# A change to a kernel

A Trainium2 kernel in raw Bass. Each change is traced through the code before it is run; then its result is given, and at the end why.

## The inputs

From the reference program:

~~~python
D_MODEL = 1024
BATCH = 1
SEQ = 512
DEPTH = 2
CTX_LEN = 256
GRID_W = 64
POOL_WINDOWS = (2, 4, 8, 16)
POOL_GROUPS = len(POOL_WINDOWS)
POOL_GROUP_DIM = D_MODEL // 8
POOL_DIM = POOL_GROUPS * POOL_GROUP_DIM
MLA_HEADS = 8
QK_NOPE = 64
QK_ROPE = 32
V_DIM = 64
Q_LORA = D_MODEL // 4
KV_LORA = D_MODEL // 8
QK_DIM = QK_NOPE + QK_ROPE
KV_OFF = POOL_DIM + Q_LORA
MIX_IN = POOL_DIM + Q_LORA + KV_LORA + QK_ROPE
MIX_OUT = POOL_DIM + MLA_HEADS * V_DIM
ROPE_THETA = 10000.0
Q_BLOCK = 128
CONV_WIDTH = 31
N_EXPERTS = 16
EXPERT_FF = D_MODEL
CAPACITY_FACTOR = 2
EPS = 1e-6
N_EVEN = (DEPTH + 1) // 2
N_ODD = DEPTH // 2
kernel_name = "hybrid_pool_mla_conformer_ecmoe_dit"
_drawn_inputs = setup_inputs
def setup_inputs(seed: int = 0) -> dict:
    key = jax.random.key(seed)
    ks = jax.random.split(key, 32)
    nrm = lambda k, shape, s: jax.random.normal(k, shape, jnp.float32) * s
    D, L = D_MODEL, DEPTH
    return {
        "x": nrm(ks[0], (BATCH, SEQ, D), 1.0),
        "c": nrm(ks[1], (BATCH, D), 1.0),
        "ctx": nrm(ks[2], (BATCH, CTX_LEN, D), 1.0),
        "c_ctx": nrm(ks[3], (D,), 1.0),
        "ada_w": nrm(ks[4], (L, D, 6 * D), 0.5 * D ** -0.5),
        "ada_b": nrm(ks[5], (L, 6 * D), 0.02),
        "norm1_g": 1.0 + nrm(ks[6], (L, D), 0.02),
        "norm2_g": 1.0 + nrm(ks[7], (L, D), 0.02),
        "mix_w_in": nrm(ks[8], (N_EVEN, D, MIX_IN), D ** -0.5),
        "pool_w": nrm(ks[9], (N_EVEN, POOL_GROUPS, POOL_GROUP_DIM, POOL_GROUP_DIM), POOL_GROUP_DIM ** -0.5),
        "pool_scale": 1.0 + nrm(ks[10], (N_EVEN, POOL_DIM), 0.1),
        "q_norm_g": 1.0 + nrm(ks[11], (N_EVEN, Q_LORA), 0.02),
        "kv_norm_g": 1.0 + nrm(ks[12], (N_EVEN, KV_LORA), 0.02),
        "w_uq": nrm(ks[13], (N_EVEN, Q_LORA, MLA_HEADS * QK_DIM), Q_LORA ** -0.5),
        "w_ukv": nrm(ks[14], (N_EVEN, KV_LORA, MLA_HEADS * (QK_NOPE + V_DIM)), KV_LORA ** -0.5),
        "mix_w_out": nrm(ks[15], (N_EVEN, MIX_OUT, D), MIX_OUT ** -0.5),
        "conv_w_pw1": nrm(ks[16], (N_ODD, D, 2 * D), D ** -0.5),
        "conv_b_pw1": nrm(ks[17], (N_ODD, 2 * D), 0.02),
        "conv_w_dw": nrm(ks[18], (N_ODD, CONV_WIDTH, D), CONV_WIDTH ** -0.5),
        "conv_b_dw": nrm(ks[19], (N_ODD, D), 0.02),
        "conv_ln_g": 1.0 + nrm(ks[20], (N_ODD, D), 0.02),
        "conv_ln_b": nrm(ks[21], (N_ODD, D), 0.02),
        "conv_w_pw2": nrm(ks[22], (N_ODD, D, D), D ** -0.5),
        "conv_b_pw2": nrm(ks[23], (N_ODD, D), 0.02),
        "router_w": nrm(ks[24], (L, D, N_EXPERTS), D ** -0.5),
        "exp_wg": nrm(ks[25], (L, N_EXPERTS, D, EXPERT_FF), D ** -0.5),
        "exp_wu": nrm(ks[26], (L, N_EXPERTS, D, EXPERT_FF), D ** -0.5),
        "exp_wd": nrm(ks[27], (L, N_EXPERTS, EXPERT_FF, D), EXPERT_FF ** -0.5),
        "final_g": 1.0 + nrm(ks[28], (D,), 0.02),
    }
def setup_inputs(seed=0):
    import zlib
    import numpy as np
    out = dict(_drawn_inputs(seed))
    spreads = {}
    factors = {'ctx': 6.266,
     'c_ctx': 2.984,
     'norm1_g': 8.0,
     'norm2_g': 6.322,
     'q_norm_g': 8.0,
     'kv_norm_g': 8.0,
     'conv_b_pw1': 28.027,
     'conv_b_dw': 26.583,
     'conv_ln_g': 37.239,
     'conv_ln_b': 53.746,
     'conv_b_pw2': 28.82,
     'final_g': 7.479}
    for name, (base, spread) in spreads.items():
        noise = np.random.default_rng([zlib.crc32(name.encode()), seed]).standard_normal(out[name].shape)
        drawn = base * np.exp(spread * noise) if base else spread * noise
        out[name] = __import__('jax').numpy.asarray(drawn.astype(out[name].dtype))
    for name, factor in factors.items():
        out[name] = (out[name] * factor).astype(out[name].dtype)
    return out
~~~

## The kernel

This version passes the check below. Parts that the changes do not touch are left out, as marked.

~~~python
import concourse.bass as bass
import numpy as np
from concourse import mybir
from contextlib import ExitStack
D = 1024
N = 512
NCTX = 256
T = N // 128
CT = NCTX // 128
KT = T + CT
K8 = D // 128
HEADS = 8
# ... lines 13 to 15 left out
QK = NOPE + ROPE
# ... lines 17 to 29 left out
EXPERTS = 16
PAIRS = EXPERTS // 2
# ... lines 32 to 34 left out
SLOTS = 6
SLOT_WORDS = 4096
NB = 6
VEC_ROWS = 2 * K8 + 4 + 2 + 1
WINDOWS = ((0, 98), (98, 98), (196, 98), (294, 75), (369, 98), (467, 45))
# ... lines 40 to 42 left out
def window_tiles(w):
    first, size = WINDOWS[w]
# ... lines 45 to 58 left out
FREQS = 64
# ... lines 60 to 62 left out
def conv_tables():
# ... lines 64 to 69 left out
        last = np.cos(angle * ((at[:, None] * nyquist) % 128))
        return even, odd, last
    def packed(at):
        even, odd, last = waves(at)
        return even, np.where(freq == 0, last, odd)
    tab = np.zeros((128, TAB_WORDS))
    for i, (w, t) in enumerate(WINDOW_PARTS):
        first, size = WINDOWS[w]
# ... lines 78 to 111 left out
def product_and_route(kind):
    first = "V" if kind == "pw2" else "S"
    o = [(kind, (0, 0), "V"), (kind, (0, 1), "V")]
    if kind == "mix":
        o += conditioning(3)
    for t in range(1, T):
        o += [(kind, (t, 0), "V")]
        if t == 1:
            o += [("hT", (0, 0), first), ("shift", (), "V")]
        if t == T - 1:
            o += [("affT", (0,), "S")]
        o += [("hT", (t - 1, 1), "V")]
        if t == T - 1:
            o += conditioning(HOLES[kind == "pw2"])
        o += [("score", (t - 1,), "S"), ("hT", (t, 0), "S"), ("logit", (t - 1,), "V")]
        o += [(kind, (t, 1), "V")]
    o += [("hT", (T - 1, 1), "V"), ("score", (T - 1,), "S"), ("logit", (T - 1,), "V"), ("affT", (1,), "V")]
    return o + [("slotT", (), "V")]
def mix_items():
    return product_and_route("mix")
def conv_items():
    def pair(kind, i):
        return [(kind, (i, 0), "V"), (kind, (i, 1), "V")]
    def turn(t):
        return [("h1T", (t, 0), "V"), ("h1T", (t, 1), "S")]
    def swish(w):
        return [("lnT", (w, 0), "S"), ("lnT", (w, 1), "S")]
# ... lines 139 to 147 stand in the diff
        g, a = glu(t, 0)
        o += [g] + conditioning(MIDDLE[t - 1]) + pair("fwd", t - 1) + [a] + pair("inv", t - 1)
        g, a = glu(t, 1)
        o += [g, a] + swish(t - 1)
    g, a = glu(3, 0)
    o += [g] + conditioning(MIDDLE[2]) + pair("fwd", 2) + [a] + pair("inv", 2)
# ... lines 154 to 161 stand in the diff
PLACES = {(n >= IN_L1, kind, args): n for n, (kind, args, _) in enumerate(ITEMS)}
def place(layer, kind, *args):
    return PLACES[(layer == 1, kind, args)]
def banks():
    out, owner = {}, {}
    def take(n, bank):
        out[n] = bank, owner.get(bank)
        owner[bank] = n
    turn = list(range(NB + 1))
    for n, item in enumerate(L0):
        if item[:2] in FIRST_HALVES:
            turn.remove(2 + FIRST_HALVES[item[:2]])
        if item[0] == "zpool":
            take(n, 2 + item[1][0])
            turn.append(2 + item[1][0])
        elif item[:2] == ("xT", (K8 - 1,)):
            out[n] = 7, None
        else:
            take(n, turn[0])
            turn.append(turn.pop(0))
# ... lines 182 to 188 stand in the diff
    return BANKS[n]
def drains(engine, through):
    return sum(e == engine for _, _, e in ITEMS[:through + 1])
PLACED = SLOTS + 3
SPARE = {n: n % PLACED - SLOTS for n in range(12 * (PAIRS - 1)) if n % PLACED >= SLOTS}
LAST_SPARED = max(SPARE)
SPARE_WORK = 3
SPARE_ONCE = 5
# ... lines 197 to 202 stand in the diff
         + [("moe0", n) for n in range(12 * PAIRS) if n not in SPARED]
         + [("pw1", q) for q in range(4)] + [("mid", 0), ("mid", 1)] + [("pw2", 0), ("pw2", 1)]
         + [("hole", 2), ("hole", 3)]
         + [("moe1", n) for n in range(12 * PAIRS) if n not in SPARED])
GRANULE = {name: g for g, name in enumerate(ORDER)}
G_MIXIN, G_MIXOUT, G_PW1, G_PW2 = (GRANULE[(name, 0)] for name in ("mixin", "mixout", "pw1", "pw2"))
MOE_GRANULES = 12 * PAIRS
def by_quarters(j, q):
    return (j == 0 and q < 2) or j == PAIRS - 1
# ... lines 212 to 218 stand in the diff
        return place(0, "ada", i)
    if name == "pw1":
        return place(1, ("pwg", "pwa")[i % 2], T - 1, i // 2)
    return {"mixin": place(0, "zlat", T - 1), "mixout": place(0, "mix", T - 1, i),
            "pw2": place(1, "pw2", T - 1, i)}[name]
class Chain:
    def __init__(self, eng, sem):
        self.eng, self.sem, self.n = eng, sem, 0
    def __call__(self, ins):
        self.n += 1
        ins.then_inc(self.sem, 1)
        self.eng.wait_ge(self.sem, self.n)
def build(nc, x_in, c_in, ctx_in, cctx_in, ada_w, ada_b, norm1_g, norm2_g, mix_w_in, pool_w, pool_scale,
# ... lines 232 to 238 left out
    with stack:
        def sb(name, shape):
            return stack.enter_context(nc.sbuf_tensor(name, shape, fp32))
        def sem(name):
            return stack.enter_context(nc.semaphore(name))
        ring = sb("ring", [128, SLOTS, SLOT_WORDS])
        x = sb("x", [128, T, D])
        xn = sb("xn", [128, T, D])
        hT = sb("hT", [128, K8, N])
        ident = sb("ident", [128, 128])[:, :]
# ... lines 249 to 255 left out
        amp = sb("amp", [128, 2, 2, 2, K8])
# ... lines 257 to 262 left out
        g1_row = sb("g1_row", [128, D])
# ... lines 264 to 269 left out
        rstd = sb("rstd", [128, 22])
# ... lines 271 to 331 left out
        xsT = cut(K8, 128)
        hot = cut(N)
        y_rows = cut(D)
# ... lines 335 to 380 left out
        xs_rows = xn[:, 0, :]
# ... lines 382 to 384 left out
        PS = stack.enter_context(nc.psum_tensor("PS", [128, 8, N], fp32))
        first_bias_in = sem("first_bias_in")
        edges_in, pads_set, pooled = map(sem, ("edges_in", "pads_set", "pooled"))
        pool_rows_in, router_in, early_sum, mix_sum, mid_sum, hole_sum = map(
            sem, ("pool_rows_in", "router_in", "early_sum", "mix_sum", "mid_sum", "hole_sum"))
        cond_in, consts_in, params_in, small_in, attn_w_in = map(
            sem, ("cond_in", "consts_in", "params_in", "small_in", "attn_w_in"))
        x_arrived = [sem(f"x_arrived{t}") for t in range(T)]
        ctx_arrived = [sem(f"ctx_arrived{t}") for t in range(CT)]
        modulated_v, modulated_s = sem("modulated_v"), sem("modulated_s")
        slot_in = [sem(f"slot_in{q}") for q in range(SLOTS)]
        spare_in = [sem(f"spare_in{i}") for i in range(5)]
        moe_used = sem("moe_used")
        ones_set, cond_ready, filled, drained_v, drained_s = map(
            sem, ("ones_set", "cond_ready", "filled", "drained_v", "drained_s"))
        drained = {"V": drained_v, "S": drained_s}
        v_chain, p_chain = sem("v_chain"), sem("p_chain")
        ssq_ready, rstd_ready, xn_ready = map(sem, ("ssq_ready", "rstd_ready", "xn_ready"))
        cols_ready, gates_saved, g1_in, g2_in = map(sem, ("cols_ready", "gates_saved", "g1_in", "g2_in"))
        late_filled, late_rows, late_turned, late_summed, late_added, section_summed = map(
            sem, ("late_filled", "late_rows", "late_turned", "late_summed", "late_added", "section_summed"))
        lat_ssq_ready, lat_rstd_ready = sem("lat_ssq_ready"), sem("lat_rstd_ready")
        q_staged, k_staged, v_staged, q_projected, k_projected, q_nope_done, k_nope_done, q_rope_done = map(
            sem, ("q_staged", "k_staged", "v_staged", "q_projected", "k_projected", "q_nope_done", "k_nope_done",
                  "q_rope_done"))
        max_step, scores_ready, bias_ready, exp_done, recip_done, exp_scaled, pT_ready, pT_drained, o_ready, o_done = map(
            sem, ("max_step", "scores_ready", "bias_ready", "exp_done", "recip_done", "exp_scaled", "pT_ready",
                  "pT_drained", "o_ready", "o_done"))
        odd_keys_set = sem("odd_keys_set")
        aff_exp_done, aff_ready, slots_ready = map(sem, ("aff_exp_done", "aff_ready", "slots_ready"))
        shift_ready, ranked = sem("shift_ready"), sem("ranked")
# ... lines 416 to 421 stand in the diff
                  "scat_added"))
        tables_in, sig_done, ln_stats_done, ln_rstd_done, ln_ready, bias_in, bias_added = map(
            sem, ("tables_in", "sig_done", "ln_stats_done", "ln_rstd_done", "ln_ready", "bias_in", "bias_added"))
        final_in, out_ready, out_done = sem("final_in"), sem("out_ready"), sem("out_done")
        block = stack.enter_context(nc.Block())
        NORM = {("n1", 0): 0, "ctx": 4, ("n2", 0): 6, ("n1", 1): 10, ("n2", 1): 14, "final": 18}
# ... lines 428 to 433 left out
        def half_column(rows, k):
            at = D // 2 * (k // 4)
            return rows[:, at + k % 4:at + D // 2:4]
        def slot(g):
            return ring[:, g % SLOTS, :]
        @block.sync
        def _(sp):
            for t in range(T):
                sp.dma_start(x[:, t, :], x_in[0, t * 128:(t + 1) * 128, :]).then_inc(x_arrived[t], 16)
                if t == 0:
                    sp.dma_start(ident, small_tab[:, 0:128]).then_inc(consts_in, 16)
            def slot_free(g):
                before = g - SLOTS
                while ORDER[before][0] == "none":
                    before -= SLOTS
                if ORDER[before][0] == "moe0":
                    sp.wait_ge(moe_used, ORDER[before][1] + 1)
                elif ORDER[before][0] == "moe1":
                    sp.wait_ge(moe_used, MOE_GRANULES + ORDER[before][1] + 1)
                elif ORDER[before][0] == "late":
                    sp.wait_ge(late_filled, 2 * LATE)
                elif ORDER[before][0] == "mid":
                    sp.wait_ge(mid_sum, K8 * (len(MIDDLE) - 1) + K8 // 2 * (ORDER[before][1] + 1))
                elif ORDER[before][0] == "hole":
                    sp.wait_ge(hole_sum, K8 // 2 * (ORDER[before][1] + 1))
                elif ORDER[before] in (("ada", 4), ("ada", 5)):
                    sp.wait_ge(early_sum, K8 // 2 * (ORDER[before][1] - 3))
                elif ORDER[before] in (("ada", 6), ("ada", 7)):
                    sp.wait_ge(mix_sum, K8 // 2 * (ORDER[before][1] - 5))
                else:
                    sp.wait_ge(filled, last_use(before) + 1)
            def load(g, parts):
                if g >= SLOTS:
                    slot_free(g)
                for dst, src in parts:
                    sp.dma_start(dst, src).then_inc(slot_in[g % SLOTS], 16)
            def load_rows(g, section, b):
                l, at = divmod(section, SECTIONS // 2)
                rows = ada_w[l, :, :].rearrange("(p h k) n -> h p k n", h=2, k=4)
# ... lines 473 to 481 left out
            def load_router(l):
                rows = router_w[l, :, :].rearrange("(h p i) e -> h p i e", h=2, i=4)
# ... lines 484 to 523 left out
            for b in range(2):
                slot_free(G_LATE + b)
                sp.dma_start(late_slot(b), ada_blocks(0)[EARLY, b, :, :, :]).then_inc(slot_in[(G_LATE + b) % SLOTS], 16)
            def load_granule(l, j, q, dst, arrived):
# ... lines 528 to 533 left out
                rows = src[j, :, q % 2, q // 2 % 2, :]
                if not isinstance(dst, tuple):
                    sp.dma_start(dst, rows).then_inc(arrived, 16)
                    return
                width = 4 * D // len(dst)
                for i, part in enumerate(dst):
                    sp.dma_start(part, rows[:, i * width:(i + 1) * width]).then_inc(arrived, 16)
            def spare_free(l, i):
                if i in (0, 2, 3) and l == 0:
                    sp.wait_ge(o_done, HEADS)
                elif i == 0:
                    sp.wait_ge(drained_v, drains("V", place(1, "inv", len(WINDOWS) - 1, 1)))
                elif i == 1:
                    sp.wait_ge(filled, place(l, "score", T - 1) + 1)
                elif i in (2, 3):
                    sp.wait_ge(filled, place(1, "lnT", len(WINDOWS) - 1, 1) + 1)
                else:
# ... lines 551 to 560 stand in the diff
            def load_experts(l):
                for n in FIRST_LOADS[l]:
                    if n in (SPARE_WORK, SPARE_ONCE):
                        i = 3 + (n == SPARE_ONCE)
                        spare_free(l, i)
# ... lines 566 to 571 left out
                for n in range(len(FIRST_LOADS[l]), MOE_GRANULES):
                    if n == G2_BEFORE:
                        sp.wait_ge(moe_used, MOE_GRANULES * l + SPARE_ONCE + 1)
                        sp.wait_ge(gates_saved, 16 * (2 + 2 * l))
                        sp.dma_start(g2_row[:, :], gates_dram[l][1].unsqueeze(0).to_broadcast([128, D])).then_inc(g2_in, 16)
                    if n in SPARE:
                        sp.wait_ge(moe_used, MOE_GRANULES * l + n - PLACED + 1)
# ... lines 579 to 581 left out
            for i in range(1, LATE):
                l, at = divmod(EARLY + i, SECTIONS // 2)
                for b in range(2):
                    sp.wait_ge(late_filled, 2 * i + b - 1)
                    sp.dma_start(late_slot(b), ada_blocks(l)[at, b, :, :, :])\
                      .then_inc(slot_in[(G_LATE + b) % SLOTS], 16)
# ... lines 588 to 595 left out
            sp.wait_ge(moe_used, LAST_SPARED + 1)
# ... lines 597 to 606 left out
            def load_middle(i, b):
                rows = ada_w[1, :, :].rearrange("(p h k) n -> h p k n", h=2, k=4)
                at = (MIDDLE[i] - SECTIONS // 2) * D
                sp.dma_start(slot(G_MID + b).rearrange("p (k n) -> p k n", k=4), rows[b, :, :, at:at + D])\
                  .then_inc(slot_in[(G_MID + b) % SLOTS], 16)
# ... lines 612 to 637 left out
        def _(pe):
            def wait_granule(g):
                pe.wait_ge(slot_in[g % SLOTS], arrivals(g))
            def transpose(o, i, rows=128):
                return nc.tensor.transpose(o, i, ident[0:rows, 0:rows])
# ... lines 643 to 656 left out
            def pool_half(g):
                n = place(0, "zpool", g)
                bank, before = bank_of(n)
# ... lines 660 to 693 left out
            def window_back(w, h, p, bank):
                size = WINDOWS[w][1]
                rows = slice(FREQS * h, FREQS * (h + 1))
# ... lines 697 to 702 left out
            def fill(n):
                l = n >= IN_L1
                kind, args, _ = ITEMS[n]
                bank, before = bank_of(n)
# ... lines 707 to 786 left out
                elif kind in ("hT", "h1T"):
# ... lines 788 to 792 left out
                    rows = x if kind == "hT" else xn
# ... lines 794 to 842 left out
                    pe.wait_ge(drained_v, drains("V", place(1, "pwa", tiles[-1], 1)))
# ... lines 844 to 881 left out
            S = [PS[:, 2 * b:2 * b + 2, :].rearrange("p a b -> p (a b)") for b in range(2)]
# ... lines 883 to 910 left out
            def turn(h, qt):
                pe.wait_ge(exp_scaled, 4 * h + qt + 1)
                if not (isinstance(h, int) and h == 0 and qt == 0):
                    pe.wait_ge(pT_drained, 4 * h + qt)
                for k in range(KT):
                    last = transpose(PT[:, k * 128:(k + 1) * 128], exps[:, qt % 2, k * 128:(k + 1) * 128])
                last.then_inc(pT_ready, 1)
# ... lines 918 to 985 left out
            for n in range(len(L0), IN_L1):
                if ITEMS[n][0] == "score" and ITEMS[n][1][0] < T - 1:
                    first_part(n)
                fill(n)
            def turn_rows(l, j):
                g = j + PAIRS * l
                pe.wait_ge(rows_in, 16 * (PAIRS * l + j + 1))
                for k in range(K8):
                    last = transpose(PS[:, k // 4, (k % 4) * 128:(k % 4 + 1) * 128], half_column(xs_rows, k))
                    if k % 4 == 3:
                        last.then_inc(xs_filled, 1)
            def arrived(l, j, q):
                if 12 * j + q == SPARE_WORK:
                    pe.wait_ge(spare_in[3], 16 * (l + 1))
                    rows = spare_work
                elif 12 * j + q == SPARE_ONCE:
                    pe.wait_ge(spare_in[4], 16 * len(spare_once) * (l + 1))
                    return list(spare_once)
                elif 12 * j + q in SPARE:
                    i = SPARE[12 * j + q]
                    turns = sum(at == i for at in SPARE.values())
                    pe.wait_ge(spare_in[i], (16, 16, 32)[i] * (turns * l + (12 * j + q) // PLACED + 1))
                    if i == 2:
                        return [part[:, k * D:(k + 1) * D] for part in spare_parts for k in range(2)]
                    rows = spare[i]
                else:
                    n = GRANULE[(f"moe{l}", 12 * j + q)]
                    wait_granule(n)
                    rows = slot(n)
                return [rows[:, i * D:(i + 1) * D] for i in range(4)]
            def one_row(k, w, lhs, bank):
                for half in range(2):
                    for e in range(2):
                        last = nc.tensor.matmul(PS[64 * e:64 * e + 64, bank + half, :],
                                                lhs[:, k, 64 * e:64 * e + 64],
# ... lines 1021 to 1039 stand in the diff
                        if scattering is not None and kk % 2 and q + kk // 2 < 6:
                            scatter_part(scattering, q + kk // 2)
# ... lines 1042 to 1061 stand in the diff
                    pe.wait_ge(silu_done, 2 * g + 2)
                    turn_rows(l, j + 1)
                if not first:
                    scatter_part(g - 1, 6)
                for k in range(K8):
                    if k % 4 == 0:
                        pe.wait_ge(act_done, 2 * g + k // 4 + 1)
                    last = transpose(PS[:, 2 + k // 4, (k % 4) * 128:(k % 4 + 1) * 128], half_column(act, k))
                    if k % 4 == 3:
                        last.then_inc(aT_filled, 1)
                if not first:
# ... lines 1073 to 1084 stand in the diff
                for j in range(PAIRS):
# ... lines 1086 to 1092 stand in the diff
            drained_through(len(ITEMS) - 1)
            mixture(1)
# ... lines 1095 to 1100 stand in the diff
                act_e.wait_ge(xn_ready, NORM[("n2", l)] + t + 1)
                act_e.dma_start(xn_dram[l][t * 128:(t + 1) * 128, :], xn[:, t % 2, :]).then_inc(xn_saved[t % 2], 16)
            def save_gate(l, s):
                act_e.dma_start(channels(gates_dram[l][s // 3]), halves(cols[:, l, s, 0, :])).then_inc(gates_saved, 16)
            def load_gate(l, saved):
                act_e.wait_ge(gates_saved, 16 * saved)
                act_e.dma_start(g1_row[:, :], gates_dram[l][0].unsqueeze(0).to_broadcast([128, D])).then_inc(g1_in, 16)
            def drain(n):
# ... lines 1109 to 1111 left out
                if engine == "S":
                    act_e.wait_ge(filled, n + 1)
                    if drains("S", n - 1):
                        act_e.wait_ge(drained_s, drains("S", n - 1))
                if kind == "zlat":
                    t = args[0]
                    act_e.wait_ge(filled, n + 1)
# ... lines 1119 to 1142 left out
                if kind == "pwg":
# ... lines 1144 to 1146 left out
                    sc.activation(sig, sig, ACT.Sigmoid).then_inc(sig_done, 1)
# ... lines 1148 to 1214 left out
                elif kind == "lnT":
                    w, i = args
                    first, size = WINDOWS[w]
# ... lines 1218 to 1236 left out
            S = [PS[:, 2 * b:2 * b + 2, :].rearrange("p a b -> p (a b)") for b in range(2)]
            def queries(h):
# ... lines 1239 to 1241 left out
                sc.activation(qT[0:NOPE, :], PS[0:NOPE, 7, :], ACT.Copy).then_inc(q_nope_done, 1)
# ... lines 1243 to 1255 left out
            def late_rows_out(h, b):
                act_e.wait_ge(late_filled, 2 * h + b + 1)
                sc.activation(ada_rows[:, b, :], PS[:, 7, :], ACT.Copy).then_inc(late_rows, 1)
# ... lines 1259 to 1280 left out
            sc.activation(kT_odd[64:128, :], kT[64:128, :], ACT.Copy).then_inc(odd_keys_set, 1)
# ... lines 1282 to 1286 left out
                    load_gate(0, 1)
            output(HEADS // 2 - 1, 1)
            act_e.wait_ge(late_added, LATE)
            save_gate(0, 5)
            for n in range(len(L0), IN_L1):
                drain(n)
            def gathered(l, g):
                act_e.wait_ge(xs_filled, g * 2 + 2)
                for i in range(4):
# ... lines 1296 to 1301 stand in the diff
                act_e.wait_ge(moe_used, g * 12 + 4)
                for half in range(2):
                    sc.activation(act[:, half * N:(half + 1) * N], PS[:, half, :], ACT.Silu).then_inc(silu_done, 1)
                act_e.wait_ge(aT_filled, g * 2 + 2)
                sc.activation(actT[:, 4:8, :].rearrange("p a b -> p (a b)"), PS[:, 3, :], ACT.Copy)\
                  .then_inc(aT_drained_s, 1)
                if more:
                    gathered(l, g + 1)
            def mixture(l):
                gathered(l, PAIRS * l)
                with act_e.Fori(0, PAIRS - 1, 1) as j:
                    pair(l, j, True)
                pair(l, PAIRS - 1, False)
            mixture(0)
# ... lines 1316 to 1327 stand in the diff
            chain = Chain(dve, v_chain)
            def normalise(m, dst, src):
                dve.wait_ge(rstd_ready, m + 1)
                v.tensor_scalar(dst, src, rstd[:, m:m + 1], None, ALU.mult).then_inc(xn_ready, 1)
            def amplitude(l, norm, samples=1):
                for i in range(samples):
                    last = v.scalar_tensor_tensor(amp[:, l, norm, i, :], cols[:, l, 3 * norm + 1, i, :], 1.0,
                                                  ng[:, l, norm, :], ALU.add, ALU.mult)
                return last
# ... lines 1337 to 1363 left out
            def choose(l):
                dve.wait_ge(drained_s, drains("S", place(l, "affT", 0)))
# ... lines 1366 to 1382 left out
                far, take, to = far_token[0:EXPERTS, :], take_far[0:EXPERTS, :], token_row[0:EXPERTS, :]
# ... lines 1384 to 1431 left out
            def window_means(g):
# ... lines 1433 to 1441 left out
                while step < width:
                    length -= step
                    to = partial[:, (step.bit_length() + 1) % 2, 0:length]
# ... lines 1445 to 1475 left out
            def drain(n):
# ... lines 1477 to 1563 left out
                elif kind == "logit":
# ... lines 1565 to 1576 left out
                    normalise(m, xn[:, t % 2, :], x[:, t, :])
                    return
                elif kind == "slotT":
                    v.tensor_copy(token_at[:, :], B[:, 0:PAIRS])
                    v.tensor_copy(token_col, B[:, 0:PAIRS])
                    v.tensor_copy(gate_col, B[:, PAIRS:2 * PAIRS]).then_inc(drained_v, 1)
                    return
                elif kind == "pwg":
                    t, c = args
                    last = v.tensor_tensor(ada_rows[:, c, :], B, pw1_rows[:, 1, c * N:(c + 1) * N], ALU.add)
                elif kind == "pwa":
                    t, c = args
                    u = xn[:, t, c * N:(c + 1) * N]
                    chain(v.tensor_tensor(u, B, pw1_rows[:, 0, c * N:(c + 1) * N], ALU.add))
                    dve.wait_ge(sig_done, 2 * t + c + 1)
                    last = v.tensor_tensor(u, u, ada_rows[:, c, :], ALU.mult)
                elif kind == "fwd":
                    w, p = args
                    if p == 0 and w:
                        dve.wait_ge(filled, place(1, "inv", w - 1, 1) + 1)
                    elif p == 0:
                        dve.wait_ge(drained_s, drains("S", place(1, "spec", 2)))
# ... lines 1599 to 1604 left out
                elif kind == "inv":
                    w, h = args
                    size = WINDOWS[w][1]
                    if w >= 2:
                        dve.wait_ge(filled, place(1, "lnT", w - 2, 1) + 1)
# ... lines 1610 to 1634 left out
            for n in range(len(L0)):
                drain(n)
# ... lines 1637 to 1640 left out
            S = [PS[:, 2 * b:2 * b + 2, :].rearrange("p a b -> p (a b)") for b in range(2)]
# ... lines 1642 to 1659 left out
            def head(h, first, more, late):
                for qt in range(T):
                    if late and qt == 3:
                        dve.wait_ge(late_turned, 2 * h + 1)
                        section_sum(h + EARLY, 0, PS[:, 7, :]).then_inc(late_summed, 1)
# ... lines 1665 to 1672 left out
                    if late and qt == 3:
                        dve.wait_ge(late_turned, 2 * h + 2)
                        section_sum(h + EARLY, 1, PS[:, 7, :]).then_inc(section_summed, 1)
# ... lines 1676 to 1696 left out
            dve.wait_ge(late_added, LATE)
            chain(amplitude(0, 1))
            for n in range(len(L0), IN_L1):
                drain(n)
                if ITEMS[n][:2] in HOLE_SUMMED:
                    hole_terms(0, *HOLE_SUMMED[ITEMS[n][:2]])
            def gathered(l, g):
                dve.wait_ge(xs_filled, g * 2 + 1)
# ... lines 1705 to 1710 stand in the diff
                    dve.wait_ge(scat_filled, g * 8 + i + 1)
# ... lines 1712 to 1723 stand in the diff
                    scattered(g - 1, range(6))
                dve.wait_ge(moe_used, g * 12 + 8)
                for half in range(2):
                    dve.wait_ge(silu_done, g * 2 + half + 1)
                    part = act[:, half * N:(half + 1) * N]
                    v.tensor_tensor(part, part, PS[:, 2 + half, :], ALU.mult).then_inc(act_done, 1)
                if not first:
                    scattered(g - 1, (6,))
                dve.wait_ge(aT_filled, g * 2 + 1)
                v.tensor_copy(actT[:, 0:4, :].rearrange("p a b -> p (a b)"), PS[:, 2, :]).then_inc(aT_drained_v, 1)
                if more:
                    gathered(l, g + 1)
                if not first:
                    scattered(g - 1, (7,))
                if first:
# ... lines 1739 to 1746 stand in the diff
                if not more:
                    scattered_last(l)
            def mixture(l):
                gathered(l, PAIRS * l)
                pair(l, 0, True, True)
                with dve.Fori(1, PAIRS - 1, 1) as j:
                    pair(l, j, False, True)
# ... lines 1754 to 1762 stand in the diff
                if ITEMS[n][:2] in HOLE_SUMMED:
                    hole_terms(1, *HOLE_SUMMED[ITEMS[n][:2]])
            dve.wait_ge(drained_v, drains("V", len(ITEMS) - 1))
            mixture(1)
            dve.wait_ge(final_in, 16)
# ... lines 1768 to 1774 stand in the diff
            p = nc.gpsimd
            chain = Chain(pool, p_chain)
            def reciprocal_root(m):
                pool.wait_ge(ssq_ready, m + 1)
                chain(p.tensor_scalar(ms[:, m:m + 1], ssq[:, m:m + 1], 1.0 / D, EPS, ALU.mult, ALU.add))
                p.tensor_tensor(rstd[:, m:m + 1], ms[:, m:m + 1], minus_half[:, :], ALU.pow).then_inc(rstd_ready, 1)
# ... lines 1781 to 1783 left out
            pool.wait_ge(filled, place(0, "cT", K8 // 2 - 1) + 1)
# ... lines 1785 to 1796 left out
            def stage_queries(h):
# ... lines 1798 to 1800 left out
                for half in range(2):
                    for axis in range(2):
                        to = QK + axis * 16 + half * 8
# ... lines 1804 to 1864 left out
def tables():
# ... lines 1866 to 1872 left out
    inv = (1.0 / (10000.0 ** (np.arange(0, 16, 2, dtype=np.float32) / 16))).astype(np.float32)
# ... lines 1874 to 1899 left out
    arrays, args = {}, []
# ... lines 1901 to 1907 left out
~~~

## The check

Each version is built for the chip and then run in the instruction-level simulator with its race detector on. The run must end, and the outputs must be finite and agree with the reference within bounds. A version can fail by a data race, a semaphore race, a deadlock, NaN or inf, wrong values, a read of memory that it has not written, or a refusal by the build. The simulator fills memory that was never written with NaN and refuses most reads of bytes that still belong to an earlier tile. The race detector takes semaphore waits and drains, with what follows from them, as order. Queue order serves between TensorE's matmuls and transposes, except in the row-tile case below; on another engine it does not order a compute instruction's write after an earlier compute instruction's read, whatever the distance. It also counts as data races, when nothing orders them, two engines on one PSUM bank and 32-partition quadrant, reads included; two matmuls from different row tiles of one tiling mode into one bank and quadrant; and two Pool instructions in which different Q7 cores both read or both write the same 16 partitions, the cores being counted from each operand's start partition. A wait on an engine's compute instruction covers its earlier compute instructions. Most reads of SBUF or PSUM bytes last written under another tensor's name are refused, padding included.

## Change 1, to the kernel above

~~~diff
--- before.py
+++ after.py
@@ -139,9 +139,9 @@
     def glu(t, n):
         return ("pwg", (t, n), "V"), ("pwa", (t, n), "V")
     spec = [("spec", (i,), "S") for i in range(3)]
-    o = turn(0) + spec
+    o = turn(0)
     g, a = glu(0, 0)
-    o += [g] + turn(1) + [a] + turn(2)
+    o += [g] + spec + turn(1) + [a] + turn(2)
     g, a = glu(0, 1)
     o += [g, a] + turn(3)
     for t in (1, 2):
@@ -154,8 +154,9 @@
     g, a = glu(3, 1)
     o += [g] + pair("fwd", 3) + swish(2) + [a] + pair("inv", 3) + pair("fwd", 4)
     o += [("pw2", (0, 0), "V")] + swish(3) + pair("inv", 4) + pair("fwd", 5)
-    o += [("pw2", (0, 1), "V")] + pair("inv", 5) + swish(4) + [("pw2", (1, 0), "V")] + swish(5)
-    return o + product_and_route("pw2")[3:]
+    o += [("pw2", (0, 1), "V")] + pair("inv", 5) + swish(4) + [("pw2", (1, 0), "V")]
+    route = product_and_route("pw2")[3:]
+    return o + route[:3] + swish(5) + route[3:]
 L0, MIX, CONV = l0_items(), mix_items(), conv_items()
 ITEMS = L0 + MIX + CONV
 IN_L1 = len(L0) + len(MIX)
@@ -182,7 +183,7 @@
     for start, end in ((len(L0), IN_L1), (IN_L1, len(ITEMS))):
         owner.clear()
         for i, n in enumerate(range(start, end)):
-            take(n, i % (NB + 1))
+            take(n, (i + (4 if start == IN_L1 else 0)) % (NB + 1))
     return out
 BANKS = banks()
 def bank_of(n):
@@ -197,6 +198,7 @@
 SPARED = (*SPARE, SPARE_WORK, SPARE_ONCE)
 FIRST_LOADS = ((2, 4, 6, 3, 8, 9, 10, 0, 1, 7, 5), (0, 1, 6, 3, 8, 9, 10, 2, 4, 7, 5))
 G2_BEFORE = 15
+SPLIT = 11
 ORDER = ([("ada", b) for b in range(4)] + [("mixin", 0), ("mixin", 1)]
          + [("ada", b) for b in range(4, 2 * EARLY)] + [("late", 0), ("late", 1), ("mixout", 0), ("mixout", 1)]
          + [("none", 0), ("none", 1), ("hole", 0), ("hole", 1)]
@@ -212,7 +214,8 @@
 G_LATE, G_MID = (GRANULE[(name, 0)] for name in ("late", "mid"))
 def arrivals(g):
     turns = {"late": LATE, "mid": len(MIDDLE), "pw1": 2, "none": 0}
-    return 16 * sum(turns.get(ORDER[n][0], 1) for n in range(g % SLOTS, g + 1, SLOTS))
+    turns.update({("moe0", SPLIT): 2, ("moe1", SPLIT): 2})
+    return 16 * sum(turns.get(ORDER[n], turns.get(ORDER[n][0], 1)) for n in range(g % SLOTS, g + 1, SLOTS))
 def last_use(g):
     name, i = ORDER[g]
     if name == "ada":
@@ -416,6 +419,8 @@
         xn_saved = [sem("xn_saved_even"), sem("xn_saved_odd")]
         iota_set, hot_built, xs_filled, xs_drained_v, xs_drained_s = map(
             sem, ("iota_set", "hot_built", "xs_filled", "xs_drained_v", "xs_drained_s"))
+        first_xs_v, first_xs_s, first_rows_used, last_half_done = map(
+            sem, ("first_xs_v", "first_xs_s", "first_rows_used", "last_half_done"))
         rows_in = sem("rows_in")
         silu_done, act_done, aT_filled, aT_drained_v, aT_drained_s, y_done, scat_filled, scat_added = map(
             sem, ("silu_done", "act_done", "aT_filled", "aT_drained_v", "aT_drained_s", "y_done", "scat_filled",
@@ -551,10 +556,23 @@
                     for saved in xn_saved:
                         sp.wait_ge(saved, 8 * T * (l + 1))
                     sp.wait_ge(drained_v, drains("V", place(l, "sel", HOLES[l], 1)))
-                    sp.wait_ge(rows_in, 16 * (PAIRS * l + 1))
             def load_spare(l, n, i):
                 load_granule(l, n // 12, n % 12, (*spare, spare_parts, spare_work, spare_once)[i], spare_in[i])
+            def load_split(l):
+                g = GRANULE[(f"moe{l}", SPLIT)]
+                rows = exp_split(l).rearrange("p (i n) -> p i n", i=4)
+                to = slot(g).rearrange("p (i n) -> p i n", i=4)
+                sp.wait_ge(first_rows_used, l + 1)
+                sp.dma_start(to[:, 0::2, :], rows[:, 0::2, :]).then_inc(slot_in[g % SLOTS], 16)
+                slot_free(g)
+                sp.dma_start(to[:, 1::2, :], rows[:, 1::2, :]).then_inc(slot_in[g % SLOTS], 16)
+            def exp_split(l):
+                w = (exp_wg, exp_wu, exp_wd)[SPLIT // 4]
+                return w[l, :, :, :].rearrange("(g e) (h p i) n -> g p e h (i n)", e=2, h=2, i=4)[0, :, SPLIT % 2, SPLIT // 2 % 2, :]
             def load_slot(l, n):
+                if n == SPLIT:
+                    load_split(l)
+                    return
                 g = GRANULE[(f"moe{l}", n)]
                 slot_free(g)
                 load_granule(l, n // 12, n % 12, slot(g), slot_in[g % SLOTS])
@@ -1021,19 +1039,52 @@
                                                 w[e][:, half * N:(half + 1) * N],
                                                 start=k == 0, stop=k == K8 - 1)
                 return last
+            def first_rows_in(l, k):
+                if k < 3:
+                    pe.wait_ge(first_xs_v, 3 * l + k + 1)
+                elif k == 3:
+                    pe.wait_ge(xs_drained_v, PAIRS * l + 1)
+                elif k < 7:
+                    pe.wait_ge(first_xs_s, 3 * l + k - 3)
+                else:
+                    pe.wait_ge(xs_drained_s, PAIRS * l + 1)
+            def last_rows(w, lhs, bank):
+                for half in range(2):
+                    for kk in range(2):
+                        for e in range(2):
+                            last = nc.tensor.matmul(PS[64 * e:64 * e + 64, bank + half, :],
+                                                    lhs[:, 6 + kk, 64 * e:64 * e + 64],
+                                                    w[2 * e + kk][:, half * N:(half + 1) * N],
+                                                    start=False, stop=kk == 1)
+                    last.then_inc(moe_used if half else last_half_done, 1)
+            def keep_rows(i):
+                nc.tensor.matmul(PS[:, i, :], ident, x[:, 2 + i // 2, (i % 2) * N:(i % 2 + 1) * N], start=True, stop=False)
             def half_products(l, j, q0, lhs, bank, scattering=None):
                 for q in range(q0, q0 + 4, 2):
                     if by_quarters(j, q):
                         for i in range(2):
                             w = arrived(l, j, q + i)
+                            if j == PAIRS - 1 and q + i == 11:
+                                last_rows(w, lhs, bank)
+                                continue
                             for kk in range(2):
+                                if j == 0 and q0 == 0:
+                                    first_rows_in(l, 2 * (q - q0 + i) + kk)
                                 last = one_row(2 * (q - q0 + i) + kk, (w[kk], w[2 + kk]), lhs, bank)
+                                if (j, q + i, kk) == (0, 0, 0):
+                                    last.then_inc(first_rows_used, 1)
                             last.then_inc(moe_used, 1)
+                            if l == 1 and j == PAIRS - 1 and q0 == 8:
+                                keep_rows(q + i - 8)
+                                if q + i == 10:
+                                    keep_rows(3)
                             if scattering is not None and q + i < 6:
                                 scatter_part(scattering, q + i)
                         continue
                     w = arrived(l, j, q), arrived(l, j, q + 1)
                     for kk in range(4):
+                        if j == 0 and q0 == 0:
+                            first_rows_in(l, 2 * (q - q0) + kk)
                         last = one_row(2 * (q - q0) + kk, (w[0][kk], w[1][kk]), lhs, bank)
                         if kk == 3:
                             last.then_inc(moe_used, 2)
@@ -1042,20 +1093,20 @@
             def scatter_part(g, i):
                 if i == 0:
                     pe.wait_ge(hot_built, g + 1)
-                    pe.wait_ge(y_done, 2 * g + 2)
-                if i >= 2:
+                if i < 2:
+                    pe.wait_ge(y_done, 2 * g + i + 1)
+                kept = g == 2 * PAIRS - 1 and i >= 4
+                if i >= 2 and not kept:
                     pe.wait_ge(scat_added, g * 8 + i - 1)
-                nc.tensor.matmul(PS[:, 6 + i % 2, :], hot[:, (i // 2) * 128:(i // 2 + 1) * 128],
-                                 y_rows[:, (i % 2) * N:(i % 2 + 1) * N], start=True, stop=True)\
+                nc.tensor.matmul(PS[:, i - 4 if kept else 6 + i % 2, :], hot[:, (i // 2) * 128:(i // 2 + 1) * 128],
+                                 y_rows[:, (i % 2) * N:(i % 2 + 1) * N], start=not kept, stop=True)\
                   .then_inc(scat_filled, 1)
-            def scatter(g):
-                for i in range(2 * T):
-                    scatter_part(g, i)
             def pair(l, j):
                 g = j + PAIRS * l
                 first, last_pair = j == 0, j == PAIRS - 1
-                pe.wait_ge(xs_drained_v, g + 1)
-                pe.wait_ge(xs_drained_s, g + 1)
+                if not first:
+                    pe.wait_ge(xs_drained_v, g + 1)
+                    pe.wait_ge(xs_drained_s, g + 1)
                 half_products(l, j, 0, xsT, 0, None if first else g - 1)
                 half_products(l, j, 4, xsT, 2, None if first else g - 1)
                 if not last_pair:
@@ -1073,12 +1124,19 @@
                     scatter_part(g - 1, 7)
                 pe.wait_ge(aT_drained_v, g + 1)
                 pe.wait_ge(aT_drained_s, g + 1)
+                if last_pair:
+                    pe.wait_ge(scat_added, g * 8)
                 half_products(l, j, 8, actT, 4)
-                if not first:
+                if not first and not last_pair:
                     pe.wait_ge(scat_added, g * 8)
                 if last_pair:
-                    scatter(g)
-                    pe.wait_ge(scat_added, g * 8 + 8)
+                    for i in range(2 * T):
+                        if l == 0 and i == 6:
+                            fill(IN_L1)
+                            fill(IN_L1 + 1)
+                        scatter_part(g, i)
+                    if l == 0:
+                        pe.wait_ge(scat_added, g * 8 + 8)
             def mixture(l):
                 keep_warm(3)
                 turn_rows(l, 0)
@@ -1086,7 +1144,7 @@
                     pair(l, j)
             drained_through(IN_L1 - 1)
             mixture(0)
-            for n in range(IN_L1, len(ITEMS)):
+            for n in range(IN_L1 + 2, len(ITEMS)):
                 if ITEMS[n][0] == "score" and ITEMS[n][1][0] < T - 1:
                     first_part(n)
                 fill(n)
@@ -1095,6 +1153,8 @@
         @block.scalar
         def _(act_e):
             sc = nc.scalar
+            def kept_tile(t):
+                return PS[:, 2 * t - 4:2 * t - 2, :].rearrange("p a b -> p (a b)")
             def square(m, source, junk):
                 sc.activation(junk, source, ACT.Square, accum_out=ssq[:, m:m + 1]).then_inc(ssq_ready, 1)
             def save_rows(l, t):
@@ -1296,6 +1356,8 @@
                     k = 4 + i
                     last = sc.activation(xsT[:, k, :], PS[:, 1, i * 128:(i + 1) * 128], ACT.Identity,
                                          bias=cols[:, l, 3, 0, k:k + 1], scale=amp[:, l, 1, 0, k:k + 1])
+                    if isinstance(g, int) and g == PAIRS * l and i < 3:
+                        last.then_inc(first_xs_s, 1)
                 last.then_inc(xs_drained_s, 1)
             def pair(l, j, more):
                 g = j + PAIRS * l
@@ -1316,12 +1378,17 @@
             for t in range(T):
                 act_e.wait_ge(scat_added, 8 * PAIRS - 8 + 2 * t + 2)
                 square(NORM[("n1", 1)] + t, x[:, t, :], xn[:, t, :])
-            for n in range(IN_L1, len(ITEMS)):
+                if t == 1:
+                    drain(IN_L1 + 1)
+            for n in range(IN_L1 + 2, len(ITEMS)):
                 drain(n)
             mixture(1)
             for t in range(T):
-                act_e.wait_ge(scat_added, 16 * PAIRS - 8 + 2 * t + 2)
-                square(NORM["final"] + t, x[:, t, :], xn[:, t, :])
+                if t < 2:
+                    act_e.wait_ge(scat_added, 16 * PAIRS - 8 + 2 * t + 2)
+                else:
+                    act_e.wait_ge(scat_filled, 16 * PAIRS - 8 + 2 * t + 2)
+                square(NORM["final"] + t, x[:, t, :] if t < 2 else kept_tile(t), xn[:, t, :])
         @block.vector
         def _(dve):
             v = nc.vector
@@ -1705,6 +1772,8 @@
                 for k in range(4):
                     last = v.tensor_scalar(xsT[:, k, :], PS[:, 0, k * 128:(k + 1) * 128], amp[:, l, 1, 0, k:k + 1],
                                            cols[:, l, 3, 0, k:k + 1], ALU.mult, ALU.add)
+                    if isinstance(g, int) and g == PAIRS * l and k < 3:
+                        last.then_inc(first_xs_v, 1)
                 last.then_inc(xs_drained_v, 1)
             def scattered(g, parts):
                 for i in parts:
@@ -1712,12 +1781,20 @@
                     part = x[:, i // 2, (i % 2) * N:(i % 2 + 1) * N]
                     v.tensor_tensor(part, part, PS[:, 6 + i % 2, :], ALU.add).then_inc(scat_added, 1)
             def scattered_last(l):
-                for t in range(T):
-                    scattered(PAIRS * l + PAIRS - 1, (2 * t, 2 * t + 1))
-                    if l == 0 and t == 0:
-                        amplitude(1, 0).then_inc(cols_ready, 1)
-                    elif l == 0:
-                        normalise(NORM[("n1", 1)] + t - 1, xn[:, t - 1, :], x[:, t - 1, :])
+                g = PAIRS * l + PAIRS - 1
+                if l:
+                    scattered(g, range(4))
+                    return
+                scattered(g, (0, 1))
+                amplitude(1, 0).then_inc(cols_ready, 1)
+                scattered(g, (2, 3))
+                normalise(NORM[("n1", 1)], xn[:, 0, :], x[:, 0, :])
+                scattered(g, (4, 5))
+                dve.wait_ge(cols_ready, 1)
+                drain(IN_L1)
+                scattered(g, (6, 7))
+                for t in range(1, T):
+                    normalise(NORM[("n1", 1)] + t, xn[:, t, :], x[:, t, :])
             def pair(l, j, first, more):
                 g = j + PAIRS * l
                 if not first:
@@ -1739,8 +1816,11 @@
                     dve.wait_ge(iota_set, l + 1)
                     dve.wait_ge(g2_in, 16 * (l + 1))
                 v.tensor_scalar(hot, token_iota, token_col[:, bass.ds(j, 1)], None, ALU.is_equal).then_inc(hot_built, 1)
-                dve.wait_ge(moe_used, g * 12 + 12)
                 for half in range(2):
+                    if more or half:
+                        dve.wait_ge(moe_used, g * 12 + 12)
+                    else:
+                        dve.wait_ge(last_half_done, l + 1)
                     v.scalar_tensor_tensor(y_rows[:, half * N:(half + 1) * N], PS[:, 4 + half, :],
                                            gate_col[:, bass.ds(j, 1)], g2_row[:, half * N:(half + 1) * N],
                                            ALU.mult, ALU.mult).then_inc(y_done, 1)
@@ -1754,9 +1834,7 @@
                 pair(l, PAIRS - 1, False, False)
             dve.wait_ge(drained_v, drains("V", IN_L1 - 1))
             mixture(0)
-            dve.wait_ge(cols_ready, 1)
-            normalise(NORM[("n1", 1)] + T - 1, xn[:, T - 1, :], x[:, T - 1, :])
-            for n in range(IN_L1, len(ITEMS)):
+            for n in range(IN_L1 + 1, len(ITEMS)):
                 drain(n)
                 if ITEMS[n][:2] in MID_SUMMED:
                     middle_terms(*MID_SUMMED[ITEMS[n][:2]])
@@ -1768,7 +1846,8 @@
             for t in range(T):
                 m = NORM["final"] + t
                 dve.wait_ge(rstd_ready, m + 1)
-                v.scalar_tensor_tensor(xn[:, t, :], x[:, t, :], rstd[:, m:m + 1], g1_row[:, :], ALU.mult, ALU.mult)\
+                rows = x[:, t, :] if t < 2 else PS[:, 2 * t - 4:2 * t - 2, :].rearrange("p a b -> p (a b)")
+                v.scalar_tensor_tensor(xn[:, t, :], rows, rstd[:, m:m + 1], g1_row[:, :], ALU.mult, ALU.mult)\
                  .then_inc(out_ready, 1)
         @block.gpsimd
         def _(pool):
~~~

### Trace

1. The hunks in order.
   - `conv_items`: `spec` moves behind `pwg (0,0)`. `swish(5)` moves behind `route[:3]`.
   - `banks`: layer 1 starts at bank 4.
   - `SPLIT = 11` and `arrivals`: granule 11 counts 32.
   - Four new semaphores: `first_xs_v`, `first_xs_s`, `first_rows_used`, `last_half_done`.
   - `sp`: the `rows_in` wait goes, and `load_split` is added.
   - PE: `first_rows_in`, `last_rows` and `keep_rows` are added. `half_products`, `scatter_part` and `pair` change, and two fills move into the last scatter.
   - Scalar: `kept_tile`, `first_xs_s`, an early `drain(IN_L1 + 1)`, and final squares taken from PSUM.
   - Vector: `first_xs_v`, `scattered_last`, half-wise y rows, an early `drain(IN_L1)`, and the final output from PSUM.

2. Item order. `product_and_route("pw2")[3:]` starts `hT(0,0), shift, hT(0,1)`, and `swish(5)` follows these. Window 5 covers rows 467 to 511, which only tile 3 of `pw2` needs, and `pw2 (3,·)` comes later. `spec` 2 is still ahead of `fwd (0,0)`, whose drain waits for `drains("S", place(1, "spec", 2))`. The storage of the `spec` operands is in left-out lines. The printed order holds.

3. Banks. Layer 1 takes 4, 5, 6, 0, 1, and so on. `fill(IN_L1)` and `fill(IN_L1 + 1)` write banks 4 and 5 before scatter part 6. Does Vector still read y products there? Part 1 waited for `y_done >= 2g+2`, so both reads are finished. Parts use banks 6 and 7. The third item, in bank 6, comes after `pe.wait_ge(scat_added, g * 8 + 8)`. Closed.

4. Can those fills deadlock? With g = 7, `fill(IN_L1)` needs `xn[:, 0, :]` normalised. Vector does that after `scattered(g, (2, 3))`, and PE has already issued parts 0 to 5. Scalar's square of tile 0 needs `scat_added >= 58`, which parts 0 and 1 give. Vector then adds parts 4 and 5 and drains `IN_L1`; PE part 6 waits for 61, which part 4 gives. No cycle.

5. `load_split`. Non-spared granules run 0, 1, 2, 4, 9, 10, 11, so 11 is the seventh and shares the slot of granule 0. Rows `0::2` are `w[0]` and `w[2]`, which kk = 0 of quarter 0 uses; `first_rows_used` is on that row's last matmul. The other half waits through `slot_free`, which is `moe_used >= 1`. Two DMAs add 32, and `arrivals` counts 32. Closed.

6. The start of a mixture, l = 0, j = 0. `turn_rows(l, 0)` transposes into `PS[:, k // 4, (k % 4) * 128:...]`: k = 0..3 fill bank 0 and k = 4..7 fill bank 1. Vector's `gathered` then runs four instructions reading `PS[:, 0, k * 128:(k + 1) * 128]`. Scalar runs four reading `PS[:, 1, i * 128:(i + 1) * 128]`. The former guard on PE was both `xs_drained_v` and `xs_drained_s` at the top of `pair`; it is now under `if not first`.

7. What replaces that guard? `by_quarters(0, 0)` is true, so for q = 0, i = 0, kk = 0 PE calls `first_rows_in(l, 0)`, which is `pe.wait_ge(first_xs_v, 1)`. Vector gives that increment after its k = 0 instruction. PE then issues `one_row(0, ..., xsT, 0)`, whose outputs are `PS[64 * e:64 * e + 64, bank + half, :]` with bank = 0. That is all 512 columns of bank 0 (half 0) and of bank 1 (half 1), on all 128 partitions, with `start=True`.

8. Is anything else between those accesses? After `first_xs_v = 1` Vector has three reads left in bank 0: columns 128 to 511, for k = 1, 2, 3. The product overwrites exactly those columns. The next wait, `first_xs_v >= 2`, stands behind the k = 0 matmuls, so it orders nothing before them. On bank 1, PE has waited for no Scalar read at all: the first `first_xs_s` wait belongs to k = 4. Scalar waits only for `xs_filled >= 2`, which the transposes give.

9. Could the granule wait save it? `arrived(l, 0, 0)` waits for a weight DMA on `slot_in`. That DMA does not wait for `xs_drained_*`, so it gives no order. The other direction is open too: Vector's k = 1 read waits for nothing from the matmul. The Trainium skill's PSUM page says that TensorE writing and another engine reading one bank and quadrant together is a collision, raised as an error rather than arbitrated, and that colliding reads mostly return wrong data. Here it is also plain overlap of bytes. Separate readiness of each `xsT` column block covers the SBUF operand only, not the PSUM bank reused as output. The fault stands, and layer 1 repeats it.

10. `last_rows`. For quarter 11 the contraction rows are 6 + kk, the former `2 * 3 + kk`, and the weights `w[2 * e + kk]` match `(w[kk], w[2 + kk])`. Half 0 closes bank 4 and increments `last_half_done`; half 1 closes bank 5 and increments `moe_used` once. Vector reads bank 4 while PE writes bank 5: different banks. Sound.

11. `scatter_part`. Part 0 reads only the first half of `y_rows`, so `y_done >= 2g+1` suffices; part 1 waits for 2g+2. In the last pair the wait for `scat_added >= g * 8` moved ahead of the down products, and Vector's part 7 of g−1 needs only work that PE issued earlier. No cycle.

12. `keep_rows` in layer 1. Are banks 0 to 3 free? `act_done` covers the gate and up products in 0 to 3. The transposes then in 2 and 3 are covered by `aT_drained_v` and `aT_drained_s`. `x` tiles 2 and 3 are complete at `scat_added >= 120`. Each bank gets `start=True`, then the scatter with `start=not kept`, which accumulates. Vector adds only parts 0 to 3, so nothing is added twice.

13. Final reads. Scalar squares `kept_tile(2)` at `scat_filled >= 126`, covering parts 4 and 5 in banks 0 and 1; tile 3 waits for 128. Vector reads the same banks after `rstd_ready`, which follows `ssq_ready` from that square, so the two readers of a bank are ordered.

14. The removed `rows_in` wait guarded `spare_once`, whose location is in left-out lines; nothing can be settled there.

15. Weighing. Steps 7 to 9 give a certain unordered pair in the first mixture: PE's first gate product writes banks 0 and 1 while Vector and Scalar still have reads of the transposed rows there. It depends on no unseen line and is met before the layer-1 changes. Corrupted values could follow, but the race detector should report the conflict first. The forecast is a data race on PSUM.

Verdict before the run: it fails with a data race (chance of passing: 3 in 100).

### Result

The version failed with a data race.

~~~text
PsumBankConflict: PSUM bank conflict (core 0): PE WRITE(PS) and the earlier DVE READ(PS) both use PSUM bank 0, partitions 0-31, and nothing orders them: the earlier instruction is DVE instruction #392 and engine PE is only synchronized with DVE instructions through #389.
Prior Instruction I-6531 : DVE TensorScalarPtr out=[dt.float32@arena_set+384:[[11498, 128], [1, 128]]] in=[dt.float32@PS_set+384:[[4096, 128], [1, 128]], dt.float32@amp_set+19:[[64, 128], [1, 1]], dt.float32@cols_set+51:[[192, 128], [1, 1]]] op0=AluOpType.mult reverse0=False op1=AluOpType.add reverse1=False apply_transpose=False is_tensor_scalar_addr=False is_scalar_tensor_tensor=False is_tensor_tensor_scan=False negate_second_output=False  update:S[xs_drained_v]++1
Current Instruction I-1909 :  PE Matmult wait:S[first_xs_v]>=1 out=[dt.float32@PS_set:[[4096, 64], [1, 512]]] in=[dt.float32@ring_set:[[24576, 128], [1, 512]], dt.float32@arena_set:[[11498, 128], [1, 64]]] start_tensor_calc=True stop_tensor_calc=False tile_size=(128, 64) tile_position=(0, 0) 
~~~

## Trying a fix

Steps 7 to 9 found this. DVE #389 is the k = 0 read, released by `first_xs_v` >= 1; #392 is the k = 3 read of bank 0. The first pair's transposed rows need banks other than 0 and 1: 2 and 3 keep the separate waits useful.

~~~diff
--- before.py
+++ after.py
@@ -1010,5 +1010,6 @@
                 pe.wait_ge(rows_in, 16 * (PAIRS * l + j + 1))
                 for k in range(K8):
-                    last = transpose(PS[:, k // 4, (k % 4) * 128:(k % 4 + 1) * 128], half_column(xs_rows, k))
+                    last = transpose(PS[:, (0 if j else 2) + k // 4, (k % 4) * 128:(k % 4 + 1) * 128],
+                                     half_column(xs_rows, k))
                     if k % 4 == 3:
                         last.then_inc(xs_filled, 1)
@@ -1355,5 +1356,6 @@
                 for i in range(4):
                     k = 4 + i
-                    last = sc.activation(xsT[:, k, :], PS[:, 1, i * 128:(i + 1) * 128], ACT.Identity,
+                    bank = 3 if isinstance(g, int) and g == PAIRS * l else 1
+                    last = sc.activation(xsT[:, k, :], PS[:, bank, i * 128:(i + 1) * 128], ACT.Identity,
                                          bias=cols[:, l, 3, 0, k:k + 1], scale=amp[:, l, 1, 0, k:k + 1])
                     if isinstance(g, int) and g == PAIRS * l and i < 3:
@@ -1771,5 +1773,6 @@
                 dve.wait_ge(xs_filled, g * 2 + 1)
                 for k in range(4):
-                    last = v.tensor_scalar(xsT[:, k, :], PS[:, 0, k * 128:(k + 1) * 128], amp[:, l, 1, 0, k:k + 1],
+                    bank = 2 if isinstance(g, int) and g == PAIRS * l else 0
+                    last = v.tensor_scalar(xsT[:, k, :], PS[:, bank, k * 128:(k + 1) * 128], amp[:, l, 1, 0, k:k + 1],
                                            cols[:, l, 3, 0, k:k + 1], ALU.mult, ALU.add)
                     if isinstance(g, int) and g == PAIRS * l and k < 3:
~~~

Gate products write banks 0 and 1 while the first rows are read from 2 and 3. Up products take those banks only after `first_rows_in` has waited for k = 3 and k = 7, hence for every read. `drained_through` should leave banks 2 and 3 free in both layers. The main risks are faults hidden until now: the storage of `spare_once`, the moved `spec` items and the early drains rest on left-out lines. Chance of passing: 77 in 100.

The patched version failed with a data race.

~~~text
RaceCondition: Single-core race (core 0)
WRITE(ada_rows) without proper synchronization with prior op READ(ada_rows) which is PE instruction #1813, but this WRITE is only synchronized with PE instructions through #1808.
Prior Instruction I-3131 :  PE Matmult wait:S[tables_in]>=80 out=[dt.float32@PS_set+1024:[[4096, 64], [1, 512]]] in=[dt.float32@ada_rows_set:[[1024, 31], [1, 512]], dt.float32@arena_set+10692:[[11498, 31], [1, 64]]] start_tensor_calc=True stop_tensor_calc=True tile_size=(32, 64) tile_position=(0, 0) 
Current Instruction I-6703 : DVE TensorTensor wait:S[drained_v]>=46 out=[dt.float32@ada_rows_set:[[1024, 128], [1, 512]]] in=[dt.float32@PS_set+3072:[[4096, 128], [1, 512]], dt.float32@arena_set+7168:[[11498, 128], [1, 512]]] op=AluOpType.add  update:S[drained_v]++1
~~~

### A second try, on top of the first

The PSUM conflict is gone; a second fault that it hid now shows. PE instruction #1813 reads 31 rows of `ada_rows[:, 0, :]` into PS+1024, which is bank 2. Layer 1 starts at bank 4, so bank 2 is the sixth item: `spec` 2. The DVE write reads PS+3072, bank 6, the third item: `pwg (0,0)`. Its drain writes `ada_rows[:, c, :]` with c = 0 after waiting only for PE's own fill of that item. The first line of change 1 in `conv_items` put `spec` behind `pwg (0,0)`; before, the fills of `spec` came first and ordered the reads. A repair can hold this first write until all three `spec` fills are done. A Vector wait on `filled` does so and keeps the new item order; later `pwg` drains follow it on Vector.

~~~diff
--- before.py
+++ after.py
@@ -1653,4 +1653,6 @@
                 elif kind == "pwg":
                     t, c = args
+                    if (t, c) == (0, 0):
+                        dve.wait_ge(filled, place(1, "spec", 2) + 1)
                     last = v.tensor_tensor(ada_rows[:, c, :], B, pw1_rows[:, 1, c * N:(c + 1) * N], ALU.add)
                 elif kind == "pwa":
~~~

The wait puts every `spec` read of `ada_rows` before Vector's first overwrite. The `spec` items take banks 0, 1 and 2, which have no earlier owner in layer 1, so their fills should need nothing from the delayed drain, and no cycle is seen in printed lines. The left-out fill and drain of `spec` could hold another dependence. The moved `swish(5)` and the kept tiles of the last scatter have not been reached and weigh most. Chance of passing: 70 in 100.

The patched version passed the check.

The pass confirms that banks 2 and 3 were free for the first pair and that the `spec` order was the second fault; the patched version was not run on a chip. It cures both. It gives up the overlap of the first `pwg` drain with the `spec` products. The second try's "after waiting only for PE's own fill" is false: its message shows `S[drained_v]>=46` too, and the fill wait is a guess at left-out lines. No run tested the moved `swish(5)` alone.

## Why change 1 failed

The deciding rule is in the check and on the PSUM page: two engines on one bank and quadrant need an order. In the passing kernel PE's waits for `xs_drained_v` and `xs_drained_s` at the top of `pair` gave it. Scalar's reads of bank 1 are open in the same way; the first message does not name them.

The second fault is a write after a read by another engine. The check takes only waits and drains, with what follows from them, as order here, and a wait on an engine's compute instruction covers its earlier compute instructions, not its later ones. While `spec` stood ahead of `pwg (0,0)`, Vector's synchronization with that fill covered the `spec` reads of `ada_rows`. Moved behind it, they were no longer covered.

A chip would be harmed: the matmul overwrites columns still to be read, and a collision raises an error and mostly spoils the reads.

The trace in hindsight. Steps 6 to 8 decided it: the dropped guard, the single `first_xs_v` wait, and a 512-column write over three pending reads. The first message confirms them.

The counts in steps 4, 5 and 13 (58, 61, 32, 126, 128) recount correctly.

The bank 1 half in step 8 was not run as a reported pair. Steps 2 and 14 stopped at left-out lines, the storage of `spec` and of `spare_once`, so "The printed order holds" in step 2 covers list order only. Step 2 looked at the drain of `fwd (0,0)` and missed that of `pwg (0,0)`. The second message settles this doubt: the `spec` matmuls read bytes of `ada_rows` that this drain overwrites, so the failing version held this second fault behind the first.

The storage of `spare_once` stays unseen. The pass of the patched version shows no simulator fault from the removed `rows_in` wait, the split load or the kept rows.

To carry over. When a whole-stage wait is split into per-block waits, check what else the old wait protected: here the PSUM banks that held the source rows and are overwritten by the first product, as well as the SBUF blocks it reads. When an item is moved behind another, check what the old order protected too: here rows of `ada_rows` that the moved item reads and the other one's drain overwrites.
